# A change to a kernel

A Trainium2 kernel in Tile. Each change is traced through the code before it is run; then its result is given, and at the end why.

## The inputs

From the reference program:

~~~python
D_MODEL = 1024
BATCH = 1
SEQ = 2048
DEPTH = 1
BRANCH_WIDTH = D_MODEL // 2
NORM_EPS = 1e-6
RET_HEADS = 4
RET_DK = BRANCH_WIDTH // (2 * RET_HEADS)
RET_DV = BRANCH_WIDTH // RET_HEADS
RET_CHUNK = 128
ROPE_BASE = 10000.0
MAX_POS_OFFSET = 1024
GLA_HEADS = 4
GLA_DK = BRANCH_WIDTH // (2 * GLA_HEADS)
GLA_DV = BRANCH_WIDTH // GLA_HEADS
GLA_GATE_RANK = 16
GLA_GATE_NORMALIZER = 16.0
GLA_CHUNK = 64
SSD_HEAD_DIM = 64
SSD_HEADS = BRANCH_WIDTH // SSD_HEAD_DIM
SSD_GROUPS = 2
SSD_STATE = 128
SSD_CONV = 4
SSD_CHUNK = 128
SSD_CONV_CH = BRANCH_WIDTH + 2 * SSD_GROUPS * SSD_STATE
RWKV_HEAD_DIM = 64
RWKV_HEADS = BRANCH_WIDTH // RWKV_HEAD_DIM
RWKV_DECAY_RANK = 64
RWKV_ICL_RANK = 64
RWKV_SHIFT_WIDTH = 3 * BRANCH_WIDTH + RWKV_DECAY_RANK + RWKV_ICL_RANK
RWKV_LN_EPS = 64e-5
MEM_TOKENS = 256
MEM_HEADS = 4
MEM_HEAD_DIM = 64
MEM_WIDTH = MEM_HEADS * MEM_HEAD_DIM
N_BRANCHES = 5
IN_TOTAL = sum(IN_SIZES)
kernel_name = 'hybrid_ret_gla_ssd_rwkv7_mem'
~~~

The reference program's inputs, by name, type and shape:

~~~text
x: float32 [1, 2048, 1024]
mem: float32 [1, 256, 1024]
positions: int32 [1, 2048]
norm_g: float32 [1, 1024]
w_in: float32 [1, 1024, 12184]
gla_gk_w2: float32 [1, 16, 256]
gla_gk_b: float32 [1, 256]
gla_norm_g: float32 [1, 128]
ssd_conv_w: float32 [1, 4, 1024]
ssd_conv_b: float32 [1, 1024]
ssd_dt_bias: float32 [1, 8]
ssd_a_log: float32 [1, 8]
ssd_d: float32 [1, 8]
ssd_norm_g: float32 [1, 512]
rwkv_mu: float32 [1, 1664]
rwkv_w0: float32 [1, 512]
rwkv_w2: float32 [1, 64, 512]
rwkv_a0: float32 [1, 512]
rwkv_a2: float32 [1, 64, 512]
rwkv_k_k: float32 [1, 512]
rwkv_k_a: float32 [1, 512]
rwkv_r_k: float32 [1, 8, 64]
rwkv_ln_g: float32 [1, 512]
rwkv_ln_b: float32 [1, 512]
mem_norm_g: float32 [1, 1024]
w_mem_kv: float32 [1, 1024, 512]
w_up_ret: float32 [1, 512, 1024]
w_up_gla: float32 [1, 512, 1024]
w_up_ssd: float32 [1, 512, 1024]
w_up_rwkv: float32 [1, 512, 1024]
w_up_mem: float32 [1, 256, 1024]
w_out: float32 [1, 1024, 1024]
final_norm_g: float32 [1024]
~~~

## The kernel

This version passes the check below. Parts that the changes do not touch are left out, as marked.

~~~python
from contextlib import ExitStack
import numpy as np
import concourse.bass as bass
import concourse.tile as tile
from concourse import mybir
from concourse._compat import with_exitstack
F32 = mybir.dt.float32
F32R = mybir.dt.float32r
I32 = mybir.dt.int32
AF = mybir.ActivationFunctionType
ALU = mybir.AluOpType
AX = mybir.AxisListType
PSUM = bass.MemoryType.PSUM
P = 128
T = 512
SEQ = 2048
D = 1024
KT = D // P
EPS = 1e-6
RW_EPS = 64e-5
BETA = 0.5 * float(np.exp(-0.5))
LN2 = float(np.log(2.0))
_OFF = {}
_o = 0
for _n, _s in (("ret_q", 256), ("ret_k", 256), ("ret_v", 512), ("ret_g", 512),
               ("gla_q", 256), ("gla_k", 256), ("gla_v", 512), ("gla_gk", 16), ("gla_g", 512),
               ("ssd_xbc", 1024), ("ssd_dt", 8), ("ssd_z", 512),
               ("rwkv", 1664), ("rwkv_g", 512), ("mem_q", 256), ("gates", 5120)):
    _OFF[_n] = _o
    _o += _s
def _groups():
    g = {}
    cols = []
    def add(name, c):
        g[name] = len(cols)
        cols.append(np.asarray(c, np.int64))
    def nat(name, key, n):
        for i in range(n):
            add(f"{name}{i}", _OFF[key] + 128 * i + np.arange(128))
    half = np.concatenate([64 * h + 2 * np.arange(32) for h in range(4)])
    for nm in ("q", "k"):
        add(f"ret_{nm}A", _OFF[f"ret_{nm}"] + half)
        add(f"ret_{nm}B", _OFF[f"ret_{nm}"] + half + 1)
    nat("ret_g", "ret_g", 4)
    nat("gla_q", "gla_q", 2)
# ... lines 46 to 50 left out
    nat("rw_g", "rwkv_g", 4)
    nat("mem_q", "mem_q", 2)
    misc = np.full(128, -1, np.int64)
    misc[0:16] = _OFF["gla_gk"] + np.arange(16)
# ... lines 55 to 58 left out
GRP, GCOLS = _groups()
NG = len(GCOLS)
BR = {"ret": 0, "gla": 1, "ssd": 2, "rwkv": 3, "mem": 4}
BRK = {"ret": 4, "gla": 4, "ssd": 4, "rwkv": 4, "mem": 2}
_PCOL = {}
# ... lines 64 to 69 left out
NPAR = _pc
_CCOL = {}
# ... lines 72 to 77 left out
NCST = _cc
INV_FREQ = (
# ... lines 80 to 84 left out
def _constants():
    c = np.zeros((128, NCST), np.float32)
    def put(name, a):
        o, s = _CCOL[name]
        c[:, o:o + s] = a
# ... lines 90 to 94 left out
    put("tri", i[:, None] <= i[None, :])
    am = np.zeros((128, 128))
    s = i % 64
    am[:, :64] = s[:, None] < np.arange(64)[None, :]
    am[:, 64:] = s[:, None] <= np.arange(64)[None, :]
    put("am", am)
    lg = np.log(1.0 - 2.0 ** (-5.0 - np.arange(4)))
    diff = i[None, :] - i[:, None]
    dec = np.stack([np.where(diff >= 0, np.exp(np.minimum(lg[h] * diff, 0.0)), 0.0) * 0.125
                    for h in range(4)], 1)
    put("dec", dec.reshape(128, 512))
    hh = i // 64
    qd = np.stack([np.exp(lg[2 * p + hh][:, None] * (i[None, :] + 1.0)) for p in range(2)], 1)
    put("qd", qd.reshape(128, 256))
    put("kd", np.exp(lg[None, :] * (127.0 - i[:, None])) * 0.125)
    put("gC", np.stack([np.exp(lg[2 * p + hh] * 128.0) for p in range(2)], 1))
    inv = np.asarray([float.fromhex(v) for v in INV_FREQ.split()], np.float32)
    put("inv", np.tile(inv, 4)[:, None])
    rst = np.ones((128, 128))
    rst[:, ::64] = 0.0
    put("rst", rst)
    bd = ((i[:, None] // 64 == i[None, :] // 64) & (i[:, None] <= i[None, :])).astype(np.int32)
    return c, bd
class K:
    def __init__(self, ctx, tc, a, nsc, dbg):
        self.ctx, self.tc, self.nc, self.a, self.nsc, self.dbg = ctx, tc, tc.nc, a, nsc, dbg
        nc = self.nc
        self.cp = ctx.enter_context(tc.tile_pool(name="cp", bufs=1))
        self.xp = ctx.enter_context(tc.tile_pool(name="xp", bufs=1))
        self.wp = ctx.enter_context(tc.tile_pool(name="wp", bufs=2))
        self.sp = ctx.enter_context(tc.tile_pool(name="sp", bufs=1))
        self.dp = ctx.enter_context(tc.tile_pool(name="dp", bufs=2, space=bass.MemoryType.DRAM))
        self.pp = ctx.enter_context(tc.tile_pool(name="pp", bufs=1, space=PSUM))
        self.n = 0
        self.strict = True
        self.fq, self.bg = [], []
        par = self.cp.tile([P, NPAR], F32, name="par")
        nc.sync.dma_start(par, a["par"])
        self.p = {k: par[:, o:o + s] for k, (o, s) in _PCOL.items()}
        cst = self.cp.tile([P, NCST], F32, name="cst")
        self.c = {k: cst[:, o:o + s] for k, (o, s) in _CCOL.items()}
        mt = [self.s((P, 2, 256)) for k in range(KT // 2)]
        self.mt = [mt[k // 2][:, k % 2, :] for k in range(KT)]
        memT = a["memT"].rearrange("(k p) m -> k p m", p=P)
        for k in range(4):
            nc.sync.dma_start(self.mt[k], memT[k])
        self.wkv = [self.raw_w(a["wkv"][0])]
        for k in range(4, KT):
            nc.sync.dma_start(self.mt[k], memT[k])
        self.wkv.append(self.raw_w(a["wkv"][1]))
        nc.sync.dma_start(cst[:, 0:256], a["cst"][:, 0:256])
        self.x0 = [self.s() for _ in range(KT)]
        for k in range(KT):
            nc.sync.dma_start(self.x0[k], self.xsrc(0)(k))
        self.bd = self.cp.tile([P, P], I32, name="bd")
        self.w2a2 = self.cp.tile([P, 512], F32, name="w2a2")
        self.gkw2 = self.cp.tile([16, 256], F32, name="gkw2")
        self.dtab = self.cp.tile([P, 2, 8], F32, name="dtab")
        def raw2():
            self.wkv += [self.raw_w(a["wkv"][p]) for p in (2, 3)]
            nc.sync.dma_start(cst[:, 256:], a["cst"][:, 256:])
            nc.sync.dma_start(self.bd, a["bd"])
            nc.sync.dma_start(self.w2a2, a["w2a2"])
            nc.sync.dma_start(self.gkw2, a["gkw2"])
            nc.sync.dma_start(self.dtab, a["dtab"].partition_broadcast(P))
        self.raw2 = raw2
        dv = self.cp.tile([P, 96], F32, name="dv")
        self.dvn = 0
        def col(n):
            o = self.dvn
            self.dvn += n
            return dv[:, o:o + n]
        self.omu = col(13)
# ... lines 168 to 183 left out
        def const(name, v):
            t = col(1)
            nc.vector.memset(t, v)
            self.cv[name] = t
        const("one", 1.0)
        self.car_rw = self.cp.tile([P, 13], F32, name="car_rw")
        nc.vector.memset(self.car_rw, 0.0)
        self.car_ssd = self.cp.tile([P, 8, 3], F32, name="car_ssd")
# ... lines 192 to 196 left out
    def derive(self):
        nc = self.nc
        self.nega = self.cp.tile([P, 8], F32, name="nega")
        nc.scalar.activation(self.nega, self.dtab[:, 1, :], AF.Exp)
        nc.vector.tensor_scalar(self.nega, self.nega, -1.0, None, ALU.mult)
        self.ones_r = self.cp.tile([P, P], F32R, name="ones_r")
        b0 = self.c["bones"][:, 0:1]
        self.act(self.ones_r, b0.to_broadcast([P, P]), AF.Copy, bias=1.0, scale=0.0)
        self.bones_r = self.cp.tile([P, P], F32R, name="bones_r")
        nc.scalar.copy(self.bones_r, self.c["bones"])
        self.l1_r = self.cp.tile([P, P], F32R, name="l1_r")
        nc.scalar.copy(self.l1_r, self.c["l1"])
        self.half_r = self.cp.tile([P, 2, P], F32R, name="half_r")
# ... lines 210 to 213 left out
        self.bcen = self.cp.tile([P, P], F32R, name="bcen")
        self.stt(self.bcen, self.c["bones"], -1.0 / 64, self.c["ident"], ALU.mult, ALU.add)
    def state(self, tag, shape):
        bufs = {"Sret": 3, "Sgla": 3, "Sssd": 1, "Srw": 2}[tag]
        t = self.sp.tile(shape, F32, tag=tag, bufs=bufs, name=self.nm(tag))
        self.nc.vector.memset(t, 0.0)
        return t
    def newstate(self, tag, shape):
        bufs = {"Sret": 3, "Sgla": 3, "Sssd": 1, "Srw": 2}[tag]
        return self.sp.tile(shape, F32, tag=tag, bufs=bufs, name=self.nm(tag))
    def states(self, tag, carried, p, n):
        S = [carried[p]]
        for c in range(0, n - 1, 4):
            t = self.s((P, 4, P))
            S += [t[:, i, :] for i in range(min(4, n - 1 - c))]
        carried[p] = self.newstate(tag, [P, P])
        return S + [carried[p]]
    def nm(self, s):
        self.n += 1
        return f"{s}_{self.n}"
    NS = 42
    FILL = {"mem": (2, 0, 2, 2, 1, 1, 3, 3), "ret": (1, 3, 0), "late": (0, 0, 0, 0), "sys": (12, 3), "chain":
            (2, 3, 2, 1, 1, 2, 4, 3), "norm": 0, "ssd": (6, 0, 3, 4, 4), "gla": (3, 1, 2, 3, 1), "eng": (0, 1,
            0, 1, 0, 1, 0, 0, 1, 1, 1, 1, 1), "rope": (3, 3)}
    def s(self, shape=(P, T), dt=F32, tag="s", bufs=None):
        return self.sp.tile(list(shape), dt, tag=tag, bufs=bufs or K.NS, name=self.nm(tag))
    def ps(self, tag, shape=(P, T)):
        bufs = {"acc": 3, "br": 3, "y": 2}[tag]
        return self.pp.tile(list(shape), F32, tag=tag, bufs=bufs, name=self.nm(tag))
    def act(self, out, in_, f, bias=0.0, scale=1.0, **kw):
        self.nc.scalar.activation(out, in_, f, bias=bias, scale=scale, **kw)
    def tt(self, out, a, b, op):
        self.nc.vector.tensor_tensor(out, a, b, op)
    def stt(self, out, a, s, b, op0, op1):
        self.nc.vector.scalar_tensor_tensor(out, a, s, b, op0, op1)
    def mm(self, out, lhsT, rhs, start=True, stop=True, after=None):
        i = self.nc.tensor.matmul(out, lhsT=lhsT, rhs=rhs, start=start, stop=stop)
        if after is not None and not self.strict:
            self.order(i, after)
        self.last = i
        return i
    def order(self, i, after):
        self.tc.add_manual_dep(i.ins, after.ins.name, mybir.DependencyInfo(
            mybir.DependencyClass.NoSync, mybir.DependencyReason.SCHED_ONLY), reason="issue order")
    def tr(self, out, in_):
        self.nc.tensor.transpose(out, in_, self.c["ident"])
    def cumsum(self, out, x):
        for c in range(4):
            cs_ = slice(c * P, (c + 1) * P)
            self.nc.vector.tensor_tensor_scan(out[:, cs_], self.c["rst"], x[:, cs_], 0.0, ALU.mult, ALU.add)
    def rsqrt(self, out, v, t=None):
        nc = self.nc
        c = 0.703952253
        t = self.s(v.shape) if t is None else t
        nc.vector.tensor_scalar(out.bitcast(I32), v.bitcast(I32), -0.5, float(0x5F1FFFF9), ALU.mult, ALU.add)
        self.tt(t, out, out, ALU.mult)
        self.stt(t, t, -1.0, v, ALU.mult, ALU.mult)
        self.stt(out, t, 2.38924456, out, ALU.add, ALU.mult)
        self.tt(t, out, out, ALU.mult)
        self.stt(t, t, -0.5 * c ** 3, v, ALU.mult, ALU.mult)
        self.stt(out, t, 1.5 * c, out, ALU.add, ALU.mult)
    def rsq_from(self, out, ss, n, eps):
        v = self.s(ss.shape)
        self.nc.vector.tensor_scalar(v, ss, 1.0 / n, eps, ALU.mult, ALU.add)
        self.rsqrt(out, v)
    def rms_short(self, xs, n, eps, between=None):
        nc = self.nc
        m = xs[0].shape[1] // P
        st = self.ps("br")
        op = None
        for i, x in enumerate(xs):
            for c in range(m):
                mm = self.mm(st[:, c:c + 1], x[:, c * P:(c + 1) * P], self.c["ones"][:, 0:1], start=(op is None),
                             stop=(i == len(xs) - 1 and c == m - 1), after=op)
                op = op or mm
        if between:
            between()
        rs = self.s((P, 4), tag="rc", bufs=4)[:, :m]
        v = self.s((P, 4), tag="rc", bufs=4)[:, :m]
        nc.vector.tensor_scalar(v, st[:, :m], 1.0 / n, eps, ALU.mult, ALU.add)
        self.rsqrt(rs, v, self.s((P, 4), tag="rc", bufs=4)[:, :m])
        out = self.ps("br")
        for c in range(m):
            self.mm(out[:, c * P:(c + 1) * P], rs[:, c:c + 1].to_broadcast([P, P]), self.c["ident"])
        return out[:, :m * P]
    def pick(self, i):
        return (self.nc.gpsimd, self.nc.vector)[K.FILL["eng"][i]]
    def fill(self, n=1):
        for _ in range(n):
            if self.fq:
                self.fq.pop(0)()
            if self.bg:
                self.bg.pop(0)()
    def split(self, src, hi, lo, eng=None):
        self.nc.scalar.copy(hi, src)
        (eng or self.nc.gpsimd).tensor_tensor(lo, src, hi.bitcast(F32), ALU.subtract)
    def parts(self, x, eng=None):
        hi, lo = self.s(x.shape, F32R), self.s(x.shape, F32R)
        self.split(x, hi, lo, eng)
        return hi, lo
    def squares(self, y, scale=1.0, eng=None):
        sq = self.s(y.shape)
        self.act(sq, y, AF.Square, scale=scale)
        return self.parts(sq, eng)
    def msum(self, out, m, xs):
        for i, x in enumerate(xs):
            self.mm(out, m, x, start=(i == 0), stop=(i == len(xs) - 1))
    def raw_w(self, src, nk=KT):
        src = src.rearrange("p (k c) -> p k c", c=P)
        raws = []
        for k0 in range(0, nk, 4):
            n = min(4, nk - k0)
            raws.append(self.wp.tile([P, 4, P], F32, tag="wraw", bufs=4, name=self.nm("wr"))[:, :n, :])
            self.nc.sync.dma_start(raws[-1], src[:, k0:k0 + n, :])
        return raws
    def split_w(self, raw, own=None):
        if own:
            hi, lo = own
        else:
            n = raw.shape[1]
            hi = self.wp.tile([P, 4, P], F32R, tag="whi", bufs=4, name=self.nm("wh"))[:, :n, :]
            lo = self.wp.tile([P, 4, P], F32R, tag="wlo", bufs=4, name=self.nm("wl"))[:, :n, :]
        self.split(raw, hi, lo, self.nc.vector if own else None)
        return hi, lo
    def load_w(self, src, nk=KT, own=None):
        return [self.split_w(raw, own and [t[:, i] for t in own]) for i, raw in enumerate(self.raw_w(src, nk))]
    def mm3(self, out, w, x, nk, ks=None):
        for k in range(nk) if ks is None else ks:
            whi, wlo = w[k // 4]
            xhi, xlo = x(k)
            for i, (lhsT, rhs) in enumerate(((whi, xhi), (whi, xlo), (wlo, xhi))):
                self.mm(out, lhsT[:, k % 4, :], rhs, start=(k + i == 0), stop=(k == nk - 1 and i == 2))
    def proj(self, g, n=T, src=None, w=None, tag="acc"):
        w = w or self.load_w(self.a["wg"][GRP[g]] if src is None else src)
        ps = self.ps(tag)
        out = ps[:, :n]
        self.mm3(out, w, lambda k: self.xh[k], KT)
        return out
    def xhat_stats(self, src, n):
        acc, rs = [], []
        def unit(k):
            t = self.s((P, n))
            self.nc.sync.dma_start(t, src(k))
            self.act(t, t, AF.Square)
            if k:
                self.tt(acc[0], acc[0], t, ALU.add)
            else:
                acc.append(t)
            if k == KT - 1:
                acc.append(self.parts(acc[0], self.nc.vector))
        def fin():
            ss = self.ps("br")[:, :n]
            self.msum(ss, self.ones_r, acc[1])
            rs.append(self.s((P, n), tag="xrs", bufs=1))
            self.rsq_from(rs[0], ss, D, EPS)
        return rs, [lambda k=k: unit(k) for k in range(KT)] + [fin]
    def xhat_tiles(self):
        hi = self.xp.tile([P, KT, T], F32R, tag="xhi", name=self.nm("xhi"))
        lo = self.xp.tile([P, KT, T], F32R, tag="xlo", name=self.nm("xlo"))
        return [(hi[:, k, :], lo[:, k, :]) for k in range(KT)]
    def xhat_scale(self, t, k, rs):
        self.stt(t, t, self.p["norm_g"][:, k:k + 1], rs, ALU.mult, ALU.mult)
    def xhat_units(self, sc, rs):
        xh = self.xhat_tiles()
        def unit(k):
            t = self.s()
            self.nc.sync.dma_start(t, self.xsrc(sc)(k))
            self.xhat_scale(t, k, rs)
            self.split(t, *xh[k], self.nc.vector)
        return xh, [lambda k=k: unit(k) for k in range(KT)]
    def xsrc(self, sc):
        x = self.a["xT"].rearrange("(k p) t -> k p t", p=P)
        return lambda k: x[k][:, sc * T:(sc + 1) * T]
    def silu2(self, z):
        th = self.s()
        self.act(th, z, AF.Tanh, scale=0.5)
        o = self.s()
        self.stt(o, th, 1.0, z, ALU.add, ALU.mult)
        return o
    def o_split(self, o, eng=None):
        hi = self.s(dt=F32R)
        lo = self.s(dt=F32R)
        self.split(o, hi, lo, eng)
        return hi, lo
    def mem_setup(self, pk):
        nc = self.nc
        self.kmd = self.dp.tile([P, 2, 256], F32, name="kmd", bufs=1)
        self.vmd = self.dp.tile([P, 2, 4, 64], F32, name="vmd", bufs=1)
# ... lines 402 to 417 left out
    def mem(self, sc):
        nc = self.nc
        res = []
        km, vm = self.s((P, 2, 256)), self.s((P, 2, 4, 64))
        nc.sync.dma_start(km, self.kmd)
        nc.sync.dma_start(vm, self.vmd)
        q, pT = [], []
        def query(p, ps=None):
            ps = self.proj(f"mem_q{p}") if ps is None else ps
            t = self.s()
            self.act(t, ps, AF.Copy, scale=0.125)
            q.append(t)
            pT.append([self.s() for _ in range(4)])
        def probs(p, c2, h):
# ... lines 432 to 436 left out
            mx = self.s((P, 2), tag="sm", bufs=8)
            nc.vector.tensor_reduce(mx, sps.rearrange("p (i m) -> p i m", i=2), AX.X, ALU.max, negate=True)
            e = self.s()
            sm = self.s((P, 2), tag="sm", bufs=8)
            for i in range(2):
                self.act(e[:, i * 256:(i + 1) * 256], sps[:, i * 256:(i + 1) * 256], AF.Exp,
                         bias=mx[:, i:i + 1], accum_out=sm[:, i:i + 1])
            rc = self.s((P, 2), tag="sm", bufs=8)
            nc.vector.reciprocal(rc, sm)
            e3 = e.rearrange("p (i m) -> p i m", i=2)
            self.tt(e3, e3, rc.unsqueeze(2).to_broadcast([P, 2, 256]), ALU.mult)
            return e
        def turn(p, c2, h, e):
            tp = self.ps("br")
            for j in range(4):
                self.tr(tp[:, j * P:(j + 1) * P], e[:, j * P:(j + 1) * P])
            t4 = tp.rearrange("p (i m t) -> p i m t", i=2, m=2)
            for m in range(2):
                o4 = pT[p][2 * h + m][:, c2 * 256:(c2 + 1) * 256].rearrange("p (i t) -> p i t", i=2)
                nc.any.tensor_copy(out=o4, in_=t4[:, :, m, :])
        def out(p):
            op = self.ps("y")
            for c in range(4):
                for h in range(2):
                    for m in range(2):
                        self.mm(op[64 * h:64 * h + 64, c * P:(c + 1) * P], vm[:, m, 2 * p + h, :],
                                pT[p][2 * h + m][:, c * P:(c + 1) * P], start=(m == 0), stop=(m == 1))
            o = self.s()
            nc.vector.tensor_copy(o, op)
            if self.dbg:
                nc.sync.dma_start(self.a["dbg_mem"][p * P:(p + 1) * P, sc * T:(sc + 1) * T], o)
            res.append(self.o_split(o))
        blocks = [(p, c2, h) for p in range(2) for c2 in range(2) for h in range(2)]
        if sc:
            query(0)
            query(1)
        else:
            w = [self.load_w(self.a["wg"][GRP[f"mem_q{p}"]]) for p in range(2)]
            qs = [self.ps("acc") for _ in range(2)]
            for k in range(KT):
                for p in range(2):
                    self.mm3(qs[p], w[p], lambda k: self.xh[k], KT, (k,))
            for p in range(2):
                query(p, qs[p])
        e = probs(*blocks[0])
        for i, b in enumerate(blocks):
            nxt = probs(*blocks[i + 1]) if i < 7 else None
            self.fill(K.FILL["mem"][i])
            turn(*b, e)
            if i == min(K.FILL["rope"][sc > 0], 6):
                self.tables = self.rope_tables(sc)
            if i == 4:
                out(0)
            e = nxt
        out(1)
        return res
    def rope_tables(self, sc):
        nc = self.nc
        pi = self.s(dt=I32)
        nc.sync.dma_start(pi, self.a["pos"][:, sc * T:(sc + 1) * T].partition_broadcast(P))
        ang = self.s()
        nc.vector.tensor_copy(ang, pi)
        nc.vector.tensor_scalar(ang, ang, self.c["inv"], None, ALU.mult)
        MAG = 12582912.0
        C1 = 6.28125
        C2 = float(np.float32(2 * np.pi - 6.28125))
        C2 = float(np.float32(int(C2 * 2 ** 22) / 2 ** 22))
        C3 = float(np.float32(2 * np.pi - 6.28125 - C2))
        PI = float(np.nextafter(np.float32(np.pi), np.float32(0)))
        outs = []
        for off, sh in ((0.0, 0.0), (0.25, float(np.pi / 2))):
            k = self.s()
            nc.vector.tensor_scalar(k, ang, float(1 / (2 * np.pi)), off, ALU.mult, ALU.add)
            nc.vector.tensor_scalar(k, k, MAG, MAG, ALU.add, ALU.subtract)
            r = self.s()
            self.stt(r, k, -C1, ang, ALU.mult, ALU.add)
            self.stt(r, k, -C2, r, ALU.mult, ALU.add)
            self.stt(r, k, -C3, r, ALU.mult, ALU.add)
            if sh:
                nc.vector.tensor_scalar(r, r, sh, None, ALU.add)
            nc.vector.tensor_scalar(r, r, PI, -PI, ALU.min, ALU.max)
            o = self.s()
            self.act(o, r, AF.Sin)
            outs.append(o)
        return outs
    def rope(self, nmq, sn, cs):
        nc = self.nc
        st = [self.s() for _ in range(2)]
        A = self.proj(f"ret_{nmq}A")
        B = self.proj(f"ret_{nmq}B")
        for i in range(2):
            t1, t2, o = self.s(), self.s(), self.s()
            if i == 0:
                self.tt(t1, A, cs, ALU.mult)
                self.tt(t2, B, sn, ALU.mult)
                nc.gpsimd.tensor_tensor(o, t1, t2, ALU.subtract)
            else:
                self.tt(t1, B, cs, ALU.mult)
                self.tt(t2, A, sn, ALU.mult)
                nc.gpsimd.tensor_tensor(o, t1, t2, ALU.add)
            for h in range(4):
                r = 64 * (h % 2) + 32 * i
                nc.sync.dma_start(st[h // 2][r:r + 32, :], o[32 * h:32 * h + 32, :])
        return st
    def v_tok(self, key):
        ps = [self.ps("acc") for _ in range(3)] + [self.ps("y")]
        for k in range(KT):
            (hi, lo), = self.load_w(self.a["wv_" + key][k], 4)
            whi, wlo = (t.rearrange("p h d -> p (h d)") for t in (hi, lo))
            xhi, xlo = self.xh[k]
            for c in range(4):
                cs_ = slice(c * P, (c + 1) * P)
                self.mm(ps[c], xhi[:, cs_], whi, start=(k == 0), stop=False)
                self.mm(ps[c], xhi[:, cs_], wlo, start=False, stop=False)
                self.mm(ps[c], xlo[:, cs_], whi, start=False, stop=(k == KT - 1))
        vs = []
        for c in range(4):
            v = self.s()
            nc_copy = (self.nc.scalar.copy, self.nc.vector.tensor_copy)[c % 2]
            nc_copy(v, ps[c])
            vs.append(v)
        return vs
    def finish(self, sc, key, h, y, sq, n_rms, gain, sg):
        ss = self.ps("br")
        self.msum(ss, self.ones_r, sq)
        rs = self.s()
        self.rsq_from(rs, ss, n_rms, EPS)
        o = self.s()
        self.stt(o, y, gain, rs, ALU.mult, ALU.mult)
        o2 = self.s()
        self.stt(o2, o, 0.5, sg, ALU.mult, ALU.mult)
        if self.dbg:
            self.nc.sync.dma_start(self.a["dbg_" + key][h * P:(h + 1) * P, sc * T:(sc + 1) * T], o2)
        return self.o_split(o2, self.pick(4))
    def finish_pair(self, sc, key, p, ys, gain, fills):
        sqs = [self.squares(y) for y in ys]
        sgs = []
        res = []
        for j in range(2):
            sgs.append(self.silu2(self.proj(f"{key}_g{2 * p + j}")))
            self.fill(fills)
        for j in range(2):
            res.append(self.finish(sc, key, 2 * p + j, ys[j], sqs[j], 128, gain, sgs[j]))
        return res
    def ret(self, sc):
# ... lines 582 to 585 left out
        V = self.v_tok("ret")
        res = []
        for p in range(2):
# ... lines 589 to 605 left out
            S = self.states("Sret", self.S_ret, p, 4)
# ... lines 607 to 634 left out
    def gla(self, sc):
# ... lines 636 to 638 left out
        V = self.v_tok("gla")
# ... lines 640 to 666 left out
        for p in range(2):
            e = es[p]
            qp = self.proj(f"gla_q{p}")
            q1, q4 = self.s(), self.s()
            self.stt(q1, qp, 0.125, e[0], ALU.mult, ALU.mult)
            self.stt(q4, qp, 0.125, e[3], ALU.mult, ALU.mult)
            kp = self.proj(f"gla_k{p}")
            k1, k3 = self.s(), self.s()
            self.tt(k1, kp, e[1], ALU.mult)
# ... lines 676 to 689 left out
            S = self.states("Sgla", self.S_gla, p, 8)
# ... lines 691 to 721 left out
    def misc(self, sc):
        nc = self.nc
        ps = self.proj("misc")
        self.mis = self.s((40, T))
        nc.scalar.copy(self.mis, ps[0:40, :])
    def steps_dt(self):
# ... lines 728 to 742 left out
        nc.vector.tensor_scalar(eq, um, 0.0, None, ALU.is_equal)
        nc.vector.tensor_scalar(um, um, 1e-30, None, ALU.max)
        nc.vector.reciprocal(um, um)
        self.tt(l, l, um, ALU.mult)
        self.tt(l, l, eq, ALU.add)
        self.tt(l, l, ax, ALU.mult)
        dt, la = m(), m()
        self.stt(dt, x, 0.0, l, ALU.max, ALU.add)
        self.tt(la, dt, self.nega.unsqueeze(1).to_broadcast([P, 4, 8]), ALU.mult)
        lhi = self.s((P, 4, 8), F32R, tag="dr", bufs=2).bitcast(F32)
# ... lines 753 to 756 left out
    def conv(self, sc, g):
        nc = self.nc
        ps = self.proj(f"ssd_x{g}")
        u = self.s((P, T + 4), tag="u", bufs=2)
        nc.gpsimd.tensor_copy(u[:, 0:3], self.car_ssd[:, g, :])
# ... lines 762 to 773 left out
    def ssd(self, sc):
# ... lines 775 to 783 left out
        def steps(c):
            out = []
            for g in range(2):
                out.append([])
                for part in (lhi, llo):
                    tl = self.s((P, 4, P), F32R)
                    nc.gpsimd.tensor_tensor(tl, tri.unsqueeze(1).to_broadcast([P, 4, P]),
                                            part[:, c, 4 * g:4 * g + 4].unsqueeze(2).to_broadcast([P, 4, P]),
                                            ALU.mult)
                    out[g].append(tl.rearrange("p h t -> p (h t)"))
            return out
        nxt = steps(0)
        for c in range(4):
# ... lines 797 to 800 left out
            S = self.S_ssd
# ... lines 802 to 862 left out
        def out(g):
            ss = self.ps("br")
            self.msum(ss, self.ones_r, sq[g])
            rs = self.s()
            self.rsq_from(rs, ss, 256, 4 * EPS)
            for p in (2 * g, 2 * g + 1):
                o = self.s()
                self.stt(o, yz[p], self.p["ssd_g"][:, p:p + 1], rs, ALU.mult, ALU.mult)
                if self.dbg:
                    nc.sync.dma_start(self.a["dbg_ssd"][p * P:(p + 1) * P, sc * T:(sc + 1) * T], o)
                res.append(self.o_split(o))
        for p in range(4):
            self.stt(yi[p], xs[p], self.p["d_skip"][:, p:p + 1], yi[p], ALU.mult, ALU.add)
            sz = self.silu2(self.proj(f"ssd_z{p}"))
            t = self.s()
            self.tt(t, yi[p], sz, ALU.mult)
# ... lines 879 to 881 left out
            if p % 2 == 0:
                sq.append(t2)
            else:
                self.pick(11).tensor_tensor(t2, t2, sq[p // 2], ALU.add)
                sq[p // 2] = self.parts(t2, self.pick(12))
# ... lines 887 to 891 left out
    def shift(self, gi):
        nc = self.nc
        ps = self.proj(f"rw{gi}")
        u = self.s((P, T + 4), tag="u", bufs=2)
        nc.gpsimd.tensor_copy(u[:, 2:3], self.car_rw[:, gi:gi + 1])
        self.act(u[:, 3:T + 3], ps, AF.Copy)
        nc.gpsimd.tensor_copy(self.car_rw[:, gi:gi + 1], u[:, T + 2:T + 3])
        o = self.s()
        self.act(o, ps, AF.Copy, scale=self.omu[:, gi:gi + 1])
        self.stt(o, u[:, 2:T + 2], self.p["mu"][:, gi:gi + 1], o, ALU.mult, ALU.add)
        return o
    def rwkv_prep(self, wa, pairs):
        nc = self.nc
        v3 = lambda t: t.rearrange("p (c t) -> p c t", t=64)
        AR, KB = [], []
        gC = self.s((P, 4, 8), tag="gC", bufs=2)
        self.bvd = self.dp.tile([4, P, T], F32, name=self.nm("bvd"), tag="bvd")
        self.vtd = self.dp.tile([T, 4, P], F32, name=self.nm("vtd"), tag="vtd")
        late = None
        for i, p in enumerate(pairs):
            cs_ = slice(p * P, (p + 1) * P)
            pc = slice(p, p + 1)
# ... lines 914 to 942 left out
            v = self.s()
            nc.vector.tensor_scalar(v, ss, 1e-24, None, ALU.max)
            m = self.s()
            self.rsqrt(m, v)
# ... lines 947 to 964 left out
            def late(p=p, rk=rk, v=v):
# ... lines 966 to 968 left out
                self.tt(bv, bps, v, ALU.mult)
                nc.sync.dma_start(self.bvd[p], bv)
                tp = self.ps("br")
                for c in range(4):
                    self.tr(tp[:, c * P:(c + 1) * P], v[:, c * P:(c + 1) * P])
                vt = self.s()
                nc.scalar.copy(vt, tp)
                nc.sync.dma_start(self.vtd[:, p, :].rearrange("(c r) d -> r c d", r=P),
                                  vt.rearrange("p (c d) -> p c d", d=P))
        self.fill(K.FILL["late"][3])
        late()
        return AR, KB, gC
    def rwkv_sys(self, AR, KB):
# ... lines 982 to 1004 left out
        X = self.s((P, 32, 32), tag="blk", bufs=3)
# ... lines 1006 to 1026 left out
        def lower(i, after=None):
            zp = self.ps("br")
            zs = self.s((P, 8, 32), tag="zs", bufs=2)
            for q in range(2):
                r1 = slice(64 * q, 64 * q + 32)
                r2 = slice(64 * q + 32, 64 * q + 64)
                for j in range(8):
                    self.mm(zp[r2, j * 32:j * 32 + 32], Ab[i][r1, j, 32:64], T11[r1, :, i * 8 + j], after=after)
                nc.vector.tensor_copy(zs[r2], zp[r2, 0:256].rearrange("p (j t) -> p j t", t=32))
            return zp, zs
        def corner(i, zp, zs):
            for q in range(2):
                r1 = slice(64 * q, 64 * q + 32)
                r2 = slice(64 * q + 32, 64 * q + 64)
                for j in range(8):
                    self.mm(zp[r1, 256 + j * 32:256 + j * 32 + 32], zs[r2, j, :], Ab[i][r2, j, 32:64])
                nc.scalar.copy(Ab[i][r1, :, 32:64], zp[r1, 256:512].rearrange("p (j t) -> p j t", t=32))
        self.fill(K.FILL["sys"][1])
        z = lower(0, self.last)
        for i in range(4):
            nxt = lower(i + 1) if i < 3 else None
            corner(i, *z)
            z = nxt
        return Ab
    def rwkv_chain(self, AR, KB, gC, Tt):
        nc = self.nc
        am = self.c["am"]
        Y = [self.s((P, 4, 128)) for _ in range(4)]
# ... lines 1055 to 1057 left out
        BV = []
        for p in range(4):
            b = self.s()
            nc.sync.dma_start(b, self.bvd[p])
            BV.append(b)
        for c in range(8):
            S = self.S_rw
            f, c4 = c // 4, c % 4
            UV = self.s((P, 8, 64))
            nc.sync.dma_start(UV[0:64], self.vtd[c * 64:c * 64 + 64, :, :].rearrange("t p (q d) -> t (p q) d", q=2))
            As = []
            for q in range(2):
# ... lines 1070 to 1092 left out
            for p, q, h, r in heads:
                i = self.mm(ys[r, p * 64:p * 64 + 64], S[r, p, :], AR[p][f][r, c4, 1, :], start=(p == 0), stop=False,
                            after=op[q])
                op[q] = op[q] or i
            Rs = self.s((P, 4, 64), tag="rs", bufs=4)
            self.tt(Rs, R2, d4(ru[:, 0:256]), ALU.add)
# ... lines 1099 to 1113 left out
            nc.vector.tensor_copy(Y[c // 2][:, :, (c % 2) * 64:(c % 2) * 64 + 64], d4(ys[:, 0:256]))
            if c % 2 == 0 and c:
                self.rwkv_norm(c // 2 - 1, Y[c // 2 - 1], BV)
            elif c == 1:
# ... lines 1118 to 1136 left out
    def rwkv_fin(self, sc, BV, sg):
        nc = self.nc
        self.fill(99)
        res = []
        for p in range(4):
            o = self.s()
            self.stt(o, BV[p], 0.5, sg[p], ALU.mult, ALU.mult)
            if self.dbg:
                nc.sync.dma_start(self.a["dbg_rwkv"][p * P:(p + 1) * P, sc * T:(sc + 1) * T], o)
            res.append(self.o_split(o, self.pick(5)))
        return res
    def rwkv(self, sc):
        sg = []
        g = [lambda p=p: sg.append(self.silu2(self.proj(f"rw_g{p}"))) for p in range(4)]
        self.fq += g
        wa = self.shift(12)
        self.nc.scalar.activation(wa[0:64, :], wa[0:64, :], AF.Tanh)
        AR, KB, gC = self.rwkv_prep(wa, range(4))
        Tt = self.rwkv_sys(AR, KB)
        BV = self.rwkv_chain(AR, KB, gC, Tt)
        self.fill(99)
        self.misc(sc)
        self.bm = [self.conv(sc, 4 + g) for g in range(2)]
        return self.rwkv_fin(sc, BV, sg)
    def gate_units(self, key, o, eng=None):
        nc = self.nc
        nk = BRK[key]
        first = self.merged is None
        if first:
            self.merged = [None] * KT
        merged = self.merged
        us = []
        for d in range(KT):
            th = []
            def gate(d=d, th=th):
                g = self.proj(f"gate{8 * BR[key] + d}")
                t = self.s()
                self.act(t, g, AF.Tanh, scale=0.5)
                th.append(t)
            def up(d=d, th=th):
                w = self.load_w(self.a["wu_" + key][d], nk)
                ps = self.ps("acc")
                self.mm3(ps, w, lambda k: o[k], nk)
                t = th[0]
                if first:
                    m = self.xp.tile([P, T], F32, tag=f"mg{d}", name=self.nm("mg"))
                    merged[d] = m
                    self.stt(m, t, 1.0, ps, ALU.add, ALU.mult)
                else:
                    self.stt(t, t, 1.0, ps, ALU.add, ALU.mult)
                    (eng or self.pick({"ret": 0, "rwkv": 1, "ssd": 2, "gla": 3}[key])).tensor_tensor(
                        merged[d], merged[d], t, ALU.add)
            us.append((gate, up))
        return us
    @staticmethod
    def inter(us):
        g, u = [a for a, _ in us], [b for _, b in us]
        out = g[:2]
        for i in range(len(us)):
            out.append(u[i])
            out += g[i + 2:i + 3]
        return out
    def half_split(self, m):
        hi, lo = self.s(dt=F32R), self.s(dt=F32R)
        self.act(hi, m, AF.Copy, scale=0.5)
        self.stt(lo, m, 0.5, hi.bitcast(F32), ALU.mult, ALU.subtract)
        return hi, lo
    def out_units(self, sc, hl, last):
        nc = self.nc
        xT = self.a["xT"].rearrange("(k p) t -> k p t", p=P)
        oT = self.a["outT"].rearrange("(k p) t -> k p t", p=P)
        ts = slice(sc * T, (sc + 1) * T)
        ys, accs = [None] * KT, [None]
        kept = {}
        if last:
            wk = [self.xp.tile([P, KT, T], F32R, tag=t, name=self.nm(t)) for t in ("xhi", "xlo")]
        def keep(d):
            i = 2 * (d - KT + 4)
            kept[d] = self.load_w(self.a["wo"][d], own=[t[:, i:i + 2, :].rearrange("p k (n c) -> p k n c", c=P)
                                                        for t in wk])
        def unit(d, cut, joint=True):
            w = kept.get(d) or self.load_w(self.a["wo"][d])
            ps = self.ps("acc")[:, cut]
            self.mm3(ps, w, lambda k: [t[:, cut] for t in hl[k]], KT)
            if ys[d] is None:
                ys[d] = self.s()
                nc.sync.dma_start(ys[d], xT[d][:, ts])
            x = ys[d][:, cut]
            self.tt(x, x, ps, ALU.add)
            sq = self.s()[:, cut]
            self.act(sq, x, AF.Square)
            if d == 0:
                accs[0] = sq
            elif joint:
                nc.vector.tensor_tensor(accs[0][:, cut], accs[0][:, cut], sq, ALU.add)
            self.act(x, x, AF.Copy, scale=self.p["fin_g"][:, d:d + 1])
            return sq
        def fin(cut, sq=None):
            if last:
                n = sq.shape[1]
                rp = self.rms_short([accs[0][:, cut], sq], D, EPS)
                rs = self.s()[:, :n]
                nc.scalar.copy(rs, rp)
            else:
                ss = self.ps("br")
                self.msum(ss, self.ones_r, self.parts(accs[0], nc.vector))
                rp = rs = self.s()
                self.rsq_from(rs, ss, D, EPS)
            for d in range(KT):
                y = ys[d][:, cut]
                if last and d % 3 == 2:
                    nc.gpsimd.tensor_tensor(y, y, rs, ALU.mult)
                else:
                    self.tt(y, y, rp, ALU.mult)
                nc.sync.dma_start(oT[d][:, ts][:, cut], y)
        def end(cut):
            for d in range(KT - 4, KT):
                sq = unit(d, cut, d < KT - 1)
            fin(cut, sq)
        full = slice(0, T)
        if not last:
            return [lambda d=d: unit(d, full) for d in range(KT)] + [lambda: fin(full)]
        return ([f for d in range(KT - 4) for f in (lambda d=d: unit(d, full), lambda d=d: keep(d + KT - 4))]
                + [lambda h=h: end(h) for h in (slice(0, T // 2), slice(T // 2, T))])
    def start(self):
        nc = self.nc
        g = self.p["mem_g"]
        xm = []
        def mem_split(k):
            hl = self.s((P, 2, 256), F32R)
            hi, lo = hl[:, 0, :], hl[:, 1, :]
            self.act(hi, self.mt[k], AF.Copy, scale=g[:, k:k + 1])
            self.stt(lo, self.mt[k], g[:, k:k + 1], hi.bitcast(F32), ALU.mult, ALU.subtract)
            xm.append((hi, lo))
        def product(p):
            self.xh = xm
            w[p] = w[p] or [self.split_w(r) for r in self.wkv[p]]
            return self.proj(None, 256, w=w[p], tag="acc" if p < 2 else "y")
        w = [None] * 4
        for k in range(4):
            mem_split(k)
        w[0] = [self.split_w(r) for r in self.wkv[0]]
        for k in range(4, KT):
            mem_split(k)
        w[1] = [self.split_w(r) for r in self.wkv[1]]
        pk = [product(p) for p in range(2)]
        acc = self.s()
        for k in range(KT):
            t = self.s() if k else acc
            self.act(t, self.x0[k], AF.Square)
            if k:
                self.tt(acc, acc, t, ALU.add)
            m = self.mt[k]
            self.act(m, m, AF.Square)
            if k:
                self.tt(self.mt[0], self.mt[0], m, ALU.add)
        self.raw2()
        rs = self.rms_short([acc], D, EPS, lambda: pk.append(product(2)))
        pk.append(product(3))
        xh = self.xhat_tiles()
        for k in range(KT + 1):
            if k < KT:
                self.xhat_scale(self.x0[k], k, rs)
                nc.scalar.copy(xh[k][0], self.x0[k])
            if k:
                hi, lo = xh[k - 1]
                (nc.gpsimd if k % 3 == 2 else nc.vector).tensor_tensor(lo, self.x0[k - 1], hi.bitcast(F32), ALU.subtract)
        return xh, pk
    def start2(self, xh, pk):
        self.strict = False
        self.mem_setup(pk)
        self.xh = xh
        self.derive()
    def run(self):
        for sc in range(self.nsc):
            last = sc + 1 == self.nsc
            self.merged = None
            o = self.mem(sc)
            self.fill(99)
            for key, nxt in (("mem", "ret"), ("ret", "rwkv"), ("rwkv", "ssd"), ("ssd", "gla")):
                us = self.gate_units(key, o)
                self.fq += self.inter(us)
                if nxt == "ssd" and not last:
                    rs, self.bg = self.xhat_stats(self.xsrc(sc + 1), T)
                o = getattr(self, nxt)(sc)
# ... lines 1322 to 1325 left out
            self.bg = []
            us = self.gate_units("gla", o, self.nc.vector if last else None)
            for gate, _ in us:
                gate()
# ... lines 1330 to 1341 left out
def hybrid_kernel(ctx: ExitStack, tc: tile.TileContext, args, nsc=SEQ // T, dbg=False):
    E = mybir.EngineType
    with tc.manual_schedule(engines={E.SP, E.Activation, E.DVE, E.Pool, E.PE}):
        k = K(ctx, tc, args, nsc, dbg)
        st = k.start()
    k.start2(*st)
    k.run()
def _layout(inputs):
# ... lines 1350 to 1354 left out
    def tiles(w):
        k, c = w.shape
        return np.ascontiguousarray(
            w.reshape(k // P, P, c // P, P).transpose(2, 1, 0, 3).reshape(c // P, P, (k // P) * P))
    w = np.concatenate([g["w_in"][0], np.zeros((D, 1), np.float32)], 1)
    a["wg"] = tiles(w[:, np.concatenate(GCOLS)])
    a["wkv"] = tiles(g["w_mem_kv"][0])
    for key in ("ret", "gla"):
        o = _OFF[key + "_v"]
        a["wv_" + key] = np.ascontiguousarray(g["w_in"][0][:, o:o + 512].reshape(KT, P, 512))
    for key in BR:
        a["wu_" + key] = tiles(g["w_up_" + key][0])
    a["wo"] = tiles(g["w_out"][0])
    par = np.zeros((P, NPAR), np.float32)
    def put(name, v):
        o, s = _PCOL[name]
        par[:, o:o + s] = v
# ... lines 1372 to 1395 left out
def kernel(**inputs):
# ... lines 1397 to 1400 left out
    for name, v in _layout(inputs).items():
        arrays[f"in_{name}_dram"] = v
        args[name] = nc.dram_tensor(f"in_{name}_dram", v.shape, mybir.dt.from_np(v.dtype),
                                    kind="ExternalInput").ap()
    args["outT"] = nc.dram_tensor("out_0_dram", (D, SEQ), F32, kind="ExternalOutput").ap()
# ... lines 1406 to 1410 left out
~~~

## The check

Each version is built for the chip and then run in the instruction-level simulator with its race detector on. The run must end, and the outputs must be finite and agree with the reference within bounds. A version can fail by a data race, a semaphore race, a deadlock, NaN or inf, wrong values, a read of memory that it has not written, or a refusal by the build. The simulator fills memory that was never written with NaN and refuses most reads of bytes that still belong to an earlier tile. Tile gives a tile its slot at its first write; tiles of one tag take their slots in the order in which the code first writes them, while other ready work may be reordered; a deadlock over slots is found when the kernel is built. The race detector takes semaphore waits and drains, with what follows from them, as order. Queue order serves between TensorE's matmuls and transposes, except in the row-tile case below; on another engine it does not order a compute instruction's write after an earlier compute instruction's read, whatever the distance. It also counts as data races, when nothing orders them, two engines on one PSUM bank and 32-partition quadrant, reads included; two matmuls from different row tiles of one tiling mode into one bank and quadrant; and two Pool instructions in which different Q7 cores both read or both write the same 16 partitions, the cores being counted from each operand's start partition. A wait on an engine's compute instruction covers its earlier compute instructions. Most reads of SBUF or PSUM bytes last written under another tensor's name are refused, padding included.

## Change 1, to the kernel above

~~~diff
--- before.py
+++ after.py
@@ -128,6 +128,7 @@
         self.n = 0
         self.strict = True
         self.fq, self.bg = [], []
+        self.kept_w, self.store_w = {}, []
         par = self.cp.tile([P, NPAR], F32, name="par")
         nc.sync.dma_start(par, a["par"])
         self.p = {k: par[:, o:o + s] for k, (o, s) in _PCOL.items()}
@@ -326,25 +327,55 @@
             raws.append(self.wp.tile([P, 4, P], F32, tag="wraw", bufs=4, name=self.nm("wr"))[:, :n, :])
             self.nc.sync.dma_start(raws[-1], src[:, k0:k0 + n, :])
         return raws
-    def split_w(self, raw, own=None):
-        if own:
-            hi, lo = own
-        else:
-            n = raw.shape[1]
-            hi = self.wp.tile([P, 4, P], F32R, tag="whi", bufs=4, name=self.nm("wh"))[:, :n, :]
-            lo = self.wp.tile([P, 4, P], F32R, tag="wlo", bufs=4, name=self.nm("wl"))[:, :n, :]
-        self.split(raw, hi, lo, self.nc.vector if own else None)
-        return hi, lo
-    def load_w(self, src, nk=KT, own=None):
-        return [self.split_w(raw, own and [t[:, i] for t in own]) for i, raw in enumerate(self.raw_w(src, nk))]
+    def pair_w(self, n):
+        t = self.wp.tile([P, 2, 4, P], F32R, tag="wt", bufs=4, name=self.nm("wt"))
+        return t[:, :, :n, :]
+    def split_w(self, raw):
+        t = self.pair_w(raw.shape[1])
+        self.split(raw, t[:, 0], t[:, 1])
+        return t
+    @staticmethod
+    def halves(t):
+        return t[:, 0], t[:, 1]
+    def load_w(self, key, nk=KT, own=None):
+        name, i = key
+        if key in self.kept_w:
+            self.flush_w()
+            out = []
+            for k0, d in self.kept_w[key]:
+                n = d.shape[2]
+                t = [x[:, k0 // 4] for x in own] if own else self.pair_w(n)
+                if own:
+                    for j in range(2):
+                        self.nc.sync.dma_start(t[j].bitcast(F32), d[:, j])
+                else:
+                    self.nc.sync.dma_start(t.bitcast(F32), d)
+                    t = self.halves(t)
+                out.append(t)
+            return out
+        raws = self.raw_w(self.a[name][i], nk)
+        self.flush_w(2 - len(raws))
+        kept, out = [], []
+        for j, raw in enumerate(raws):
+            t = self.split_w(raw)
+            d = self.dp.tile([P, 2, raw.shape[1], P], F32, name=self.nm("kw"), tag=f"kw_{name}_{i}_{j}", bufs=1)
+            self.store_w.append((d, t))
+            kept.append((4 * j, d))
+            out.append(self.halves(t))
+        self.kept_w[key] = kept
+        return out
+    def flush_w(self, n=0):
+        while len(self.store_w) > max(n, 0):
+            d, t = self.store_w.pop(0)
+            self.nc.sync.dma_start(d, t.bitcast(F32))
     def mm3(self, out, w, x, nk, ks=None):
         for k in range(nk) if ks is None else ks:
             whi, wlo = w[k // 4]
             xhi, xlo = x(k)
             for i, (lhsT, rhs) in enumerate(((whi, xhi), (whi, xlo), (wlo, xhi))):
                 self.mm(out, lhsT[:, k % 4, :], rhs, start=(k + i == 0), stop=(k == nk - 1 and i == 2))
-    def proj(self, g, n=T, src=None, w=None, tag="acc"):
-        w = w or self.load_w(self.a["wg"][GRP[g]] if src is None else src)
+    def proj(self, g, n=T, w=None, tag="acc"):
+        w = w or self.load_w(("wg", GRP[g]))
         ps = self.ps(tag)
         out = ps[:, :n]
         self.mm3(out, w, lambda k: self.xh[k], KT)
@@ -471,7 +502,7 @@
             query(0)
             query(1)
         else:
-            w = [self.load_w(self.a["wg"][GRP[f"mem_q{p}"]]) for p in range(2)]
+            w = [self.load_w(("wg", GRP[f"mem_q{p}"])) for p in range(2)]
             qs = [self.ps("acc") for _ in range(2)]
             for k in range(KT):
                 for p in range(2):
@@ -541,7 +572,7 @@
     def v_tok(self, key):
         ps = [self.ps("acc") for _ in range(3)] + [self.ps("y")]
         for k in range(KT):
-            (hi, lo), = self.load_w(self.a["wv_" + key][k], 4)
+            (hi, lo), = self.load_w(("wv_" + key, k), 4)
             whi, wlo = (t.rearrange("p h d -> p (h d)") for t in (hi, lo))
             xhi, xlo = self.xh[k]
             for c in range(4):
@@ -1174,7 +1205,7 @@
                 self.act(t, g, AF.Tanh, scale=0.5)
                 th.append(t)
             def up(d=d, th=th):
-                w = self.load_w(self.a["wu_" + key][d], nk)
+                w = self.load_w(("wu_" + key, d), nk)
                 ps = self.ps("acc")
                 self.mm3(ps, w, lambda k: o[k], nk)
                 t = th[0]
@@ -1212,10 +1243,10 @@
             wk = [self.xp.tile([P, KT, T], F32R, tag=t, name=self.nm(t)) for t in ("xhi", "xlo")]
         def keep(d):
             i = 2 * (d - KT + 4)
-            kept[d] = self.load_w(self.a["wo"][d], own=[t[:, i:i + 2, :].rearrange("p k (n c) -> p k n c", c=P)
+            kept[d] = self.load_w(("wo", d), own=[t[:, i:i + 2, :].rearrange("p k (n c) -> p k n c", c=P)
                                                         for t in wk])
         def unit(d, cut, joint=True):
-            w = kept.get(d) or self.load_w(self.a["wo"][d])
+            w = kept.get(d) or self.load_w(("wo", d))
             ps = self.ps("acc")[:, cut]
             self.mm3(ps, w, lambda k: [t[:, cut] for t in hl[k]], KT)
             if ys[d] is None:
@@ -1270,15 +1301,15 @@
             xm.append((hi, lo))
         def product(p):
             self.xh = xm
-            w[p] = w[p] or [self.split_w(r) for r in self.wkv[p]]
+            w[p] = w[p] or [self.halves(self.split_w(r)) for r in self.wkv[p]]
             return self.proj(None, 256, w=w[p], tag="acc" if p < 2 else "y")
         w = [None] * 4
         for k in range(4):
             mem_split(k)
-        w[0] = [self.split_w(r) for r in self.wkv[0]]
+        w[0] = [self.halves(self.split_w(r)) for r in self.wkv[0]]
         for k in range(4, KT):
             mem_split(k)
-        w[1] = [self.split_w(r) for r in self.wkv[1]]
+        w[1] = [self.halves(self.split_w(r)) for r in self.wkv[1]]
         pk = [product(p) for p in range(2)]
         acc = self.s()
         for k in range(KT):
~~~

### Trace

1. Hunks in order.
 - `__init__` adds `kept_w` (a dict) and `store_w` (a list).
 - `split_w`/`load_w` are replaced. Tags `whi` and `wlo` give way to one tag `wt`, [P,2,4,P] F32R, bufs 4. DRAM tiles `kw_{name}_{i}_{j}` appear in `dp`, bufs 1. `flush_w` issues delayed stores.
 - `proj` loses `src` and takes its weights by key.
 - `mem`, `v_tok`, `up`, `keep` and `unit` pass keys `(name, index)`.
 - `start` wraps `split_w` in `halves`.

2. SBUF space. The old tags took 4·2048 bytes for `whi` and 4·2048 for `wlo`, 16384 bytes per partition. The new tag takes 4·(2·4·128·4) = 4·4096 = 16384 bytes. Growth is zero. `wraw` is unchanged.

3. Shapes on a first load. For `("wg", g)` nk is 8, so `raw_w` returns two tiles of [P,4,P]. `pair_w(4)` gives [P,2,4,P], and `split(raw, t[:, 0], t[:, 1])` writes both halves. `out` holds `halves(t)`, and `mm3` unpacks `whi, wlo = w[k // 4]` for k//4 of 0 and 1. For `wu_mem` nk is 2: one raw of [P,2,P], t is [P,2,2,P], d is [P,2,2,P], and k runs over 0 and 1 only. For `wv_ret` nk is 4, one entry, and `(hi, lo), =` unpacks it. The half [P,4,128] is contiguous in the free dimension, so `"p h d -> p (h d)"` holds. Bytes past n=2 in a slot are neither written nor read. Shapes agree.

4. Who writes `lo`, and does the Pool write respect the slot? One tile now has two writers, ACT for `hi` and Pool for `lo`. The ACT copy is the first write and waits for the slot. The Pool subtract reads `hi.bitcast(F32)`, so it follows the ACT copy and therefore the release. Ordered through that read.

5. Can the delayed store hold a slot too long? A tile is released only after its store, and that store is written in a later call. Trip by trip with two raws: load 1 finds `store_w` empty, writes tiles 0 and 1, and queues two stores. Load 2 calls `flush_w(2 - 2)`, issues both stores, then writes tiles 2 and 3. Load 3 issues stores 2 and 3 before it writes tiles 4 and 5, whose slots belong to tiles 0 and 1. Those stores stand earlier in the code. With one raw the call is `flush_w(1)`: one store stays, one is added, so at most two are pending. The tile four back always has its store written. Mixed case: a one-raw load leaves two, and a following two-raw load flushes to zero. No slot waits for a store that stands behind it.

6. Matmul readers against slots. `mem` at sc 0 loads both `mem_q` weights, four tiles, then runs all k. Only four are held, so the count just fits. The tiles from `start` are consumed by `product` before that. `proj`, `v_tok` and `up` run their matmuls directly after the load, and `fill` is never called between the two. In `start`, `w[0]` and `w[1]` fill four slots, products 0 and 1 read them, and `w[2]` and `w[3]` follow. Code order is therefore a valid slot order, with no cycle visible.

7. The SP order: `raw_w` issues its loads before `flush_w` issues the earlier stores. Can a raw load wait for something behind the store? A `wraw` slot is freed by the splits of two or more loads back. Those splits need `wt` slots, whose stores were flushed in the call before. The stores of the previous call wait for splits whose raws are already loaded. No circle.

8. Second use, sc 1. The key hits, `self.flush_w()` empties the list, so every store is written before any load of `d`. The last store of sc 0 is also flushed here if it was still pending. Does the DRAM write land before the read? The Trainium skill's DMA page says that two DMAs on one queue are not ordered and that the completion semaphore must be waited for. Here `d` is a pool tile, written and read under its own name, and the dependency is tracked as for `bvd` and `kmd`. Each tag is unique with bufs 1 and created once, since `kept_w[key]` is set on the first call. No second tile takes its bytes.

9. Does each key hit with the same size? `d.shape[2]` is n. `t = self.pair_w(n)` matches `d` as [P,2,n,P]. The transfer is F32 to F32 through `t.bitcast(F32)`. The DMA page ties a cast, and any float32r destination, to GpSimd; the bitcast removes the cast, so SP may issue it. Store side: `t.bitcast(F32)` to F32 `d`, likewise plain. Partitions are dim 0 on every SBUF side.

10. Are the values the same? The stored bits are those of the rounded `hi` and `lo`, moved without conversion. The matmul in later blocks reads the same bits that a fresh split would give. Could the build object to F32R operands last written by a DMA as F32? The Trainium skill does not say that such an operand needs a rounding producer. The passing code makes `bones_r` and `l1_r` by `scalar.copy` instead of a bitcast, which leaves a doubt but is no rule. This stays open as a risk.

11. `keep` in the last block (sc 3). `out_units` ran earlier for sc 0, so `("wo", d)` is in `kept_w` for d 0 to 7. `own` holds two views [P,2,4,128], and `x[:, k0 // 4]` gives [P,4,128] for k0 of 0 and 4. `d[:, j]` is [P,4,P]. Each list `[hi, lo]` unpacks in `mm3`. For d=4, i=0 covers tiles 0:2; for d=7, i=6 covers 6:8. All eight rows of `xhi`/`xlo` are covered without overlap. The first write of the new `xhi` tile waits for the old readers by tag, bufs 1. The writer is now a DMA instead of ACT and Vector, still a tracked access. The call site of `out_units` is partly left out. The first-use path ignores `own`, which would matter only with one block; `nsc` is 4.

12. `unit` for d below 4 calls `load_w(("wo", d))`, a hit in the last block; for d of 4 and above `kept.get(d)` serves both cuts, so `wt` is not held across cuts.

13. Remaining callers. `product` passes `w=`, so `load_w(("wg", GRP[None]))` is not reached, because `w or` short-circuits on a non-empty list. No printed call uses `src=` on `proj`. `mem_setup`, `gla`, `ret`, `ssd` and others are partly left out, and their unseen lines are not judged.

14. DRAM growth: roughly 10,900 projected columns times 1024 rows times 8 bytes is near 90 MB, plus the V, up and output weights. The big-picture page gives 24 GiB per core pair, so the memory itself suffices; an allocator limit is not stated.

15. Weighing. No certain fault was found. The riskiest new access is the read of `d` in a later block, closed by `self.flush_w()` before it and by the tracked DRAM tile. The slot risk is closed by `self.flush_w(2 - len(raws))`. What remains is a builder check on F32R operands filled by DMA (step 10), not supported by any stated rule. The forecast is a pass.

Verdict before the run: it passes the check (chance of passing: 70 in 100).

### Result

The version passed the check. It also gave the right result on a Trainium2 chip.

## Why change 1 passed

A near version produced NaN or inf:

~~~text
NonfiniteError: kw_1928_8860 has 131072 nan elements, 100%
~~~

From that version to this one:

~~~diff
--- before.py
+++ after.py
@@ -341,4 +341,5 @@
         name, i = key
         if key in self.kept_w:
+            self.flush_w()
             out = []
             for k0, d in self.kept_w[key]:
~~~

The weak point is the delayed store. A first load only appends `(d, t)` to `store_w`; the DMA that fills `d` exists only when `flush_w` pops it. A miss flushes down to `2 - len(raws)`, so up to two stores stay queued after any load.

If a later load hits such a key, its read of `d` is written before the write. Tile can then draw no dependency of the read on the write, because the code has issued no write yet. `self.flush_w()` at the top of the hit branch issues every queued store before the first read of `d`, so the tile dependency makes the read wait.

The near version lacks exactly that line. Its message names a `kw` tile, 131072 NaN, 100%: 128·2·4·128 = 131072, one whole four-row-block tile that no store had filled. Likely it is a pair left queued after the last misses, since hits there flush nothing; the message does not name the key. The rule, that the simulator fills memory that was never written with NaN, comes from the check. The same read on a chip without the line was not run.

The trace in hindsight. Step 8 decided it: `self.flush_w()` empties the list, "so every store is written before any load of `d`".

Step 14 is false in "roughly 10,900 projected columns": the printed sizes sum to 12184, and less the two 512-wide V blocks that is 11160, about 91 MB before padding; its conclusion stands.

Step 11 rests on left-out lines of `run` for "`out_units` ran earlier for sc 0".

Step 5's count covers misses alone; hits also take `wt` slots, which the same flush keeps safe.

The result settles step 10's doubt: F32R operands filled by DMA through `bitcast(F32)` build and compute correctly here. It also settles step 14's allocator limit.

To carry over. When a cached value's store is queued for later issue, check that every path that reads the cached copy, the hit path included, issues the pending store earlier in the code, because Tile can order a read only after a write already written.
